# A change to a kernel

A Trainium2 kernel in raw Bass. Each change is traced through the code before it is run; then its result is given, and at the end why.

## The inputs

From the reference program:

~~~python
D_MODEL = 1024
BATCH = 1
SEQ = 1024
DEPTH = 1
CHUNK = 64
HEAD_DIM = 64
RWKV_WIDTH = D_MODEL // 2
RWKV_HEADS = RWKV_WIDTH // HEAD_DIM
ATTN_WIDTH = D_MODEL - RWKV_WIDTH
ATTN_HEADS = ATTN_WIDTH // HEAD_DIM
KV_HEADS = 2
GQA_GROUP = ATTN_HEADS // KV_HEADS
KV_WIDTH = KV_HEADS * HEAD_DIM
WINDOW = 128
WINDOW_CHUNKS = WINDOW // CHUNK
DECAY_LORA = 64
AAA_LORA = 64
GATE_LORA = 128
D_FF = -(-8 * D_MODEL // (3 * 256)) * 256
NORM_EPS = 1e-6
GN_EPS = 64e-5
L2_EPS = 1e-12
NEG_INF = -1e30
RWKV_IN_WIDTH = 3 * RWKV_WIDTH + DECAY_LORA + AAA_LORA + GATE_LORA
IN_WIDTH = RWKV_IN_WIDTH + ATTN_WIDTH + 2 * KV_WIDTH
kernel_name = "hybrid_rwkv7_swa_sink_alibi_block"
_drawn_inputs = setup_inputs
def setup_inputs(seed: int = 0) -> dict:
    key = jax.random.key(seed)
    ks = jax.random.split(key, 24)
    nrm = lambda k, shape, s: jax.random.normal(k, shape, jnp.float32) * s
    L = DEPTH
    return {
        "x": nrm(ks[0], (BATCH, SEQ, D_MODEL), 1.0),
        "norm_mix_g": 1.0 + nrm(ks[1], (L, D_MODEL), 0.02),
        "w_in": nrm(ks[2], (L, D_MODEL, IN_WIDTH), D_MODEL ** -0.5),
        "mu_shift": jax.random.uniform(ks[3], (L, RWKV_IN_WIDTH), jnp.float32),
        "w0": nrm(ks[4], (L, RWKV_WIDTH), 0.5),
        "w_up": nrm(ks[5], (L, DECAY_LORA, RWKV_WIDTH), DECAY_LORA ** -0.5),
        "a0": nrm(ks[6], (L, RWKV_WIDTH), 0.5),
        "a_up": nrm(ks[7], (L, AAA_LORA, RWKV_WIDTH), AAA_LORA ** -0.5),
        "g_up": nrm(ks[8], (L, GATE_LORA, RWKV_WIDTH), GATE_LORA ** -0.5),
        "k_k": 0.85 + nrm(ks[9], (L, RWKV_WIDTH), 0.05),
        "k_a": 1.0 + nrm(ks[10], (L, RWKV_WIDTH), 0.05),
        "r_k": nrm(ks[11], (L, RWKV_HEADS, HEAD_DIM), 0.1),
        "gn_g": 1.0 + nrm(ks[12], (L, RWKV_WIDTH), 0.02),
        "gn_b": nrm(ks[13], (L, RWKV_WIDTH), 0.02),
        "sinks": nrm(ks[14], (L, ATTN_HEADS), 1.0),
        "w_out": nrm(ks[15], (L, D_MODEL, D_MODEL), D_MODEL ** -0.5),
        "norm_ffn_g": 1.0 + nrm(ks[16], (L, D_MODEL), 0.02),
        "w_gate_up": nrm(ks[17], (L, D_MODEL, 2 * D_FF), D_MODEL ** -0.5),
        "w_down": nrm(ks[18], (L, D_FF, D_MODEL), D_FF ** -0.5),
        "norm_final_g": 1.0 + nrm(ks[19], (D_MODEL,), 0.02),
    }
def setup_inputs(seed=0):
    import zlib
    import numpy as np
    out = dict(_drawn_inputs(seed))
    spreads = {}
    factors = {'norm_mix_g': 3.053,
     'k_k': 36.311,
     'gn_g': 21.847,
     'gn_b': 21.98,
     'sinks': 25.272,
     'norm_ffn_g': 4.128,
     'norm_final_g': 8.056}
    for name, (base, spread) in spreads.items():
        noise = np.random.default_rng([zlib.crc32(name.encode()), seed]).standard_normal(out[name].shape)
        drawn = base * np.exp(spread * noise) if base else spread * noise
        out[name] = __import__('jax').numpy.asarray(drawn.astype(out[name].dtype))
    for name, factor in factors.items():
        out[name] = (out[name] * factor).astype(out[name].dtype)
    return out
~~~

## The kernel

This version passes the check below. Parts that the changes do not touch are left out, as marked.

~~~python
from contextlib import ExitStack
import numpy as np
import concourse.bass as bass
from concourse import mybir
ALU = mybir.AluOpType
ACT = mybir.ActivationFunctionType
AX_X = mybir.AxisListType.X
F32 = mybir.dt.float32
F32R = mybir.dt.float32r
U32 = mybir.dt.uint32
P = 128
T = 1024
D = 1024
NT = T // P
KD = D // P
HD = 64
H = 8
NP = H // 2
# ... lines 19 to 22 left out
FF = 2816
HALF = 512
GROUPS = [6, 8, 8]
PLAIN = 2
PAIRS = FF // P - PLAIN
BAND = 192
DECAY = float(np.exp(-0.5))
# ... lines 30 to 35 left out
R_MU, R_A0, R_KK, R_KA, R_RK, R_GG, R_GB, R_N1, R_N2, R_END = np.cumsum(
    [0, NRW, NP, NP, NP, NP, NP, NP, KD, KD]).tolist()
# ... lines 38 to 62 left out
def hybrid_block(nc, x_t, par_in, w_in, w0, w_up, a_up, g_up, sinks, w_out, w_gate_up, w_down, norm_final_g,
                 consts, bias_in, out):
    root = ExitStack()
    def sem(name):
        return root.enter_context(nc.semaphore(name))
    BASE = (nc.sbuf_base + 31) // 32 * 32
    K = 1024
    def at(name, kb, shape, dt=F32):
        return nc.alloc_sbuf_tensor_at(name, shape, dt, offset=BASE + int(kb * K))
# ... lines 72 to 74 left out
    x_dram = nc.dram_tensor("x1_scratch", (P, KD, T), F32, kind="Internal").ap()
    h_dram = nc.dram_tensor("hid_scratch", (FF // P, P, T), F32, kind="Internal").ap()
    d_i = nc.dram_tensor("inv_scratch", (64 * (16 * P + 16),), F32, kind="Internal").ap()
    with root:
# ... lines 79 to 112 left out
            def result(self, eng, job, t):
                b = self.bank_of[job]
                eng.wait_ge(full[b], self.before(job, t) + 1)
                return bank[b]
            def emptied(self, eng, job, t):
                eng.wait_ge(free[self.bank_of[job]], self.before(job, t) + 1)
            def read(self, ins, job):
                ins.then_inc(free[self.bank_of[job]], 1)
        class Order:
            def __init__(self, eng, name):
                self.eng, self.sem, self.n, self.turn, self.per = eng, sem(name), 0, 0, 0
            def __call__(self, ins):
                ins.then_inc(self.sem, 1)
                self.n += 1
                self.eng.wait_ge(self.sem, self.turn + self.n)
            def tile(self, t, per):
                assert self.per in (0, per) and (not self.per or self.n == self.origin + per)
                if not self.per:
                    self.origin, self.per = self.n, per
                self.turn, self.n = t * per, self.origin
            def leave(self, tiles):
                assert self.n == self.origin + self.per
                self.n, self.turn, self.per = self.origin + self.per * tiles, 0, 0
        cst = at("cst", 0, [P, C_END])
        par = at("par", 7.0625, [P, R_END])
# ... lines 138 to 185 left out
        S, Sn = at("S", 142, [P, NP, P]), at("Sn", 144, [P, NP, P])
# ... lines 187 to 192 left out
        LA, LV, LM, LY = (at(n, kb, [64, w]) for n, kb, w in (("LA", 197, 320), ("LV", 198.5, 320), ("LM", 200, 512),
# ... lines 194 to 196 left out
        x1 = at("x1", 72, [P, KD, T])
        RING2 = 104
        x1hi, x1lo = at("x1hi", 128, [P, KD, T], F32R), at("x1lo", 160, [P, KD, T], F32R)
        xsq = at("xsq", 192, [P, 2, T])
# ... lines 201 to 207 stand in the diff
        sum1, sum2, land_c = at("sum1", 100, [P, HALF]), at("sum2", 102, [P, HALF]), at("land_c", 100, [P, 2, HALF])
        raw_a = at("raw_a", 104, [P, 4, HALF])
        strips = at("strips", 128, [P, 4, 2, HALF])
        raw_b = at("raw_b", 160, [P, 4, 2, HALF])[:, :, 1, :]
        p1 = [strips[:, i, 1, :] for i in range(2)]
        p5, sum4 = (strips[:, i, 1, :] for i in (2, 3))
# ... lines 214 to 226 left out
        class Layer:
# ... lines 228 to 235 left out
            def load(self, sp, s, turn, tile, rows=0, first=False):
                if not first:
                    sp.wait_ge(self.ring.lo_ready, 2 * turn + (2 * self.t0 + s - 1))
                sp.dma_start(self.ring.raw[:, s, 0:self.kt, :],
                             self.view[bass.ds(tile, 1), :, rows:rows + self.kt, :].rearrange("o p k c -> (o p) k c")
                             ).then_inc(self.ring.landed[s], 16)
            def split_hi(self, act, s, turn, first=False):
                act.wait_ge(self.ring.landed[s], 16 * turn + (16 * self.t0 + 16))
                if isinstance(turn, int) and turn == self.first and self.follows is not None:
                    self.follows.J.result(act, f"{s}1", turn - 1)
                elif isinstance(turn, int) and turn == 0 and self.prev is not None:
                    self.prev.J.result(act, f"{s}1", self.prev.n - 1)
                elif not first:
                    act.wait_ge(full[self.J.bank_of[f"{s}1"]], self.J.before(f"{s}1", turn))
                act.activation(self.ring.hi[:, s, 0:self.kt, :], self.ring.raw[:, s, 0:self.kt, :], ACT.Copy
                               ).then_inc(self.ring.hi_ready, 1)
            def split_lo(self, dve, s, turn):
                dve.wait_ge(self.ring.hi_ready, 2 * turn + (2 * self.t0 + s + 1))
                dve.tensor_tensor(self.ring.lo[:, s, 0:self.kt, :], self.ring.raw[:, s, 0:self.kt, :],
                                  self.ring.hi[:, s, 0:self.kt, :].bitcast(F32), ALU.subtract
                                  ).then_inc(self.ring.lo_ready, 1)
# ... lines 257 to 273 left out
            def some(self, pe, s, half, turn, ahi, alo, ks, low, high, ready):
                if low == 0:
                    pe.wait_ge(self.ring.lo_ready, 2 * turn + (2 * self.t0 + s + 1))
                    self.J.claim(pe, f"{s}{half}", turn)
                c = slice(half * HALF, half * HALF + HALF)
                for n in range(low, high):
                    if s == half == 0:
                        ready(n)
                    for i, (wpart, apart) in enumerate(((self.ring.hi, ahi), (self.ring.hi, alo), (self.ring.lo, ahi))):
                        mm = pe.matmul(bank[self.J.bank_of[f"{s}{half}"]][:, :], wpart[:, s, ks[n], :], apart[:, ks[n], c],
                                       start=n == 0 and i == 0, stop=n == len(ks) - 1 and i == 2)
                if high == len(ks):
                    self.J.done(mm, f"{s}{half}")
# ... lines 287 to 297 left out
        ring1, ring2 = Ring("ring1", RING1), Ring("ring2", RING2)
# ... lines 299 to 391 left out
        def stage1_vector(dve):
            dve.memset(small[:, 32:33], EPS).then_inc(s_c0, 1)
            dve.wait_ge(s_par, 16)
            def low(k):
                dve.wait_ge(s_hh, k + 1)
                dve.scalar_tensor_tensor(hlo[:, k, :], xin[:, k, :], par[:, R_N1 + k:R_N1 + k + 1],
                                         hhi[:, k, :].bitcast(F32), ALU.mult, ALU.subtract).then_inc(s_hl, 1)
# ... lines 399 to 427 left out
                dve.tensor_scalar(dg[:, t, :], ident, small[:, 16 + t:17 + t], None, ALU.mult).then_inc(s_dg, 1)
            for n in range(2):
# ... lines 430 to 436 stand in the diff
        s_zd = sem("s_zd")
        s_rnx, s_tm, s_gm = sem("s4_rnx"), sem("s4_tm"), sem("s4_gm")
        s_sqr, s_nrm, s_root, s_rn, s_prod = (sem(f"s4_{n}") for n in ("sq", "nrm", "root", "rn", "prod"))
# ... lines 440 to 606 left out
        def stage2_tensor(pe):
# ... lines 608 to 616 left out
            def sums(p):
                if p == 0:
                    VT.claim(pe, "ss", 0)
                pe.wait_ge(s_sqr, p + 1)
                for t in range(NT):
                    mm = pe.matmul(bank[7][:, 8 * t + 2 * p:8 * t + 2 * p + 2], sq[:, t * P:(t + 1) * P],
                                   cst[:, C_PAIR:C_PAIR + 2], start=t == 0 and p == 0, stop=t == NT - 1 and p == NP - 1,
                                   skip_group_check=True)
                mm.then_inc(s_ssp, 1) if p < NP - 1 else VT.done(mm, "ss")
# ... lines 626 to 637 left out
            def last_turns(turn, s, half):
# ... lines 639 to 644 left out
                elif 6 <= n <= 9:
                    if n == 6:
                        pe.wait_ge(s_wd, 1)
                        pe.wait_ge(s_wup, 32)
                        pe.wait_ge(s_z2, 4)
                    decay(2 * n - 12, 2 * n - 11)
            for turn in range(nsh, NIN // 2):
# ... lines 652 to 658 stand in the diff
                 [(f"sc{p}", p) for p in range(NP)] + [("rn", 0), ("g", 7), ("bs", 1)])
# ... lines 660 to 676 left out
        def stage3_gpsimd(pool):
# ... lines 678 to 894 left out
        class Plan:
# ... lines 896 to 907 left out
            def result(self, eng, job, t):
                b, n = self.at[job, t]
                eng.wait_ge(full[b], n + 1)
                return bank[b]
            def bank(self, job, t):
                return bank[self.at[job, t][0]]
            def emptied(self, eng, job, t):
                b, n = self.at[job, t]
                eng.wait_ge(free[b], n + 1)
            def read(self, ins, job, t):
                ins.then_inc(free[self.at[job, t][0]], 1)
        def plan_cum(t):
            return [("cum0", t, 1), ("cum1", t, 7)] if t < NT else []
        def plan_next(t):
            return ([("bt", t, 0), ("kt", t, 3)] if t < NT - 1 else []) + (
                [("k2", t, 1), ("k3", t, 7)] if t < NT else [])
# ... lines 924 to 933 stand in the diff
            order5 += [("R", t, 0), ("O", t, 5), ("U", t, 2)]
            order5 += ([("S", t, 3)] if t < NT - 1 else []) + plan_k(t + 1) + plan_next(t + 1) + plan_b(t + 2)
        C = Plan(order5 + [("ot", NT - 1, 7)])
        OUT = Layer(ring2, w_out, KD, KD // 2)
        s_m, s_mlo, s_xr = sem("s_mhi"), sem("s_mlo"), sem("s_xr")
# ... lines 939 to 1244 left out
        def stage5_vector(dve):
# ... lines 1246 to 1332 left out
            for t in range(NT):
# ... lines 1334 to 1354 left out
                if not last:
# ... lines 1356 to 1358 left out
                    for e in range(2):
                        r = slice(HD * e, HD * e + HD)
                        ins = dve.tensor_tensor(Sn[r, :, r], b[r, :].rearrange("p (a n) -> p a n", a=NP)[:, :, r],
# ... lines 1362 to 1369 left out
                ins = dve.tensor_tensor(oc[:, :, :], o, mean.unsqueeze(2).to_broadcast([P, H, HD]), ALU.subtract)
# ... lines 1371 to 1382 left out
        s_x1, s_xsq, s_x1hi, s_x1lo, s_acc, s_dg2 = (sem(f"s6_{n}") for n in ("x1", "xsq", "x1hi", "x1lo", "acc", "diag"))
        N2 = Jobs([("col", 4), ("rs0", 4), ("rs1", 5)])
        N2.end(1)
        def layer_of(b):
# ... lines 1387 to 1392 stand in the diff
            C.result(sp, "y21", NT - 1)
            for s in range(2):
                OUT.load(sp, s, 0, s, first=True)
            C.result(sp, "U", NT - 1)
            sp.dma_start(x1[:, 4:8, :], x_t[:, 4:8, :]).then_inc(s_xr, 16)
            for s in range(2):
                OUT.load(sp, s, 1, 2 + s)
            for k in range(KD):
                s = k % 2
                if k + 4 < KD:
                    OUT.load(sp, s, (k + 4) // 2, k + 4)
# ... lines 1404 to 1410 stand in the diff
                    OUT.products(pe, s, turn, mhi, mlo)
        def norm2_tensor(pe):
# ... lines 1413 to 1428 left out
            return between
        def stage6_scalar(act):
# ... lines 1431 to 1436 stand in the diff
                act.wait_ge(s_mlo, KD)
                act.activation(x1hi[:, k, :], x1[:, k, :], ACT.Copy, scale=par[:, R_N2 + k:R_N2 + k + 1]).then_inc(s_x1hi, 1)
# ... lines 1439 to 1448 stand in the diff
                b = N2.result(act, f"rs{half}", 0)
                N2.read(act.activation(rsb2[:, half * HALF:(half + 1) * HALF], b[:, :], ACT.Copy), f"rs{half}")
        def stage6_vector(dve):
# ... lines 1452 to 1459 left out
            for k in range(KD):
# ... lines 1461 to 1464 left out
                for half in range(2):
# ... lines 1466 to 1469 left out
                    dve.sem_inc(s_x1, 1)
                if k >= 2:
                    add_squares(k - 1)
                dve.wait_ge(s_x1hi, k + 1)
# ... lines 1474 to 1493 stand in the diff
        gu_order, slot, place, parts = [], {}, {}, {}
        for i, j in enumerate(("p1", "p6", "p5", "p2", "p7", "p3", "p4")):
# ... lines 1496 to 1506 left out
        for n in range(PAIRS):
# ... lines 1508 to 1518 stand in the diff
            if (j, n) in parts:
                eng.wait_ge(s_part, parts[j, n] + 1)
            else:
                V.result(eng, CHAIN[j], n)
        def raw_tiles(n):
            return raw_b if n % 2 else raw_a
# ... lines 1525 to 1528 left out
        def landing(f):
            g = group_of(f)
# ... lines 1531 to 1537 stand in the diff
            return sum(landing(g)[0] == i for g in range(f))
        def stage7_sync(sp):
            for s in range(2):
                GUC.load(sp, s, 1, 1 + s * FF // P)
            def load(n):
                for s in range(2):
                    f = n + PLAIN
                    sp.dma_start(raw_tiles(n)[:, 2 * s:2 * s + 2, :],
                                 w_gate_up[f + s * FF // P, :, :, :].rearrange("p (a k) c -> p a (k c)", a=2)
                                 ).then_inc(s_raw[n % 2], 16)
# ... lines 1548 to 1559 stand in the diff
            spill(0)
            GUC.J.result(sp, "11", 1)
            load(1)
            spill(1)
            for n in range(PAIRS):
                sp.wait_ge(s_alo, place["p4", n] + 1)
                if n + 2 < PAIRS:
# ... lines 1567 to 1578 stand in the diff
            for k in range(KD - 1):
                sp.dma_start(x1[:, k, :], x_dram[:, k, :]).then_inc(s_xr2[k // 4], 16)
            spill(PAIRS - 1 + PLAIN)
            sp.wait_ge(s_hl7, GROUPS[0])
# ... lines 1583 to 1649 stand in the diff
                if j in ("p1", "p2", "p4"):
                    act.wait_ge(s_raw[n % 2], 32 * (n // 2) + 32)
                else:
                    act.wait_ge(s_sums, 4 * n + {"p5": 1, "p6": 2, "p7": 3, "p3": 4}[j])
                if n == 0:
                    act.wait_ge(s_tlo, 4)
                act.activation(ahi[:, slot[j], :], weight_part(j, n), ACT.Copy).then_inc(s_ahi, 1)
            def hidden_high(f):
                g = group_of(f)
                i, src = landing(f)
                if g == 0:
# ... lines 1661 to 1680 stand in the diff
                high(j, 0)
            def keep_p1(n):
# ... lines 1683 to 1685 left out
                act.activation(p1[n % 2], V.bank("X", n)[:, :], ACT.Copy).then_inc(s_p1, 1)
# ... lines 1687 to 1689 left out
            for n in range(PAIRS):
                more = n + 1 < PAIRS
# ... lines 1692 to 1710 stand in the diff
                    high("p3", n + 1)
# ... lines 1712 to 1715 left out
                if more:
                    if n + 2 < PAIRS:
                        high("p1", n + 2)
                    high("p4", n + 1)
                else:
# ... lines 1721 to 1737 stand in the diff
            def gate(f):
                for half, c in enumerate((lows, highs)):
                    b = GUC.J.result(dve, f"0{half}", f)
                    if f:
                        dve.wait_ge(s_sil, 2 * f - 1 + half)
                    GUC.J.read(dve.tensor_tensor(gat[half][:, :], b[:, :], rsb2[:, c], ALU.mult), f"0{half}")
# ... lines 1744 to 1760 stand in the diff
                                  ).then_inc(s_alo, 1)
            def hidden_low(f):
                g = group_of(f)
                dve.wait_ge(s_hh7, f + 1)
                hi, lo = (m[:, f - first_of[g], :].rearrange("p (a n) -> p a n", a=2) for m in HID[g])
# ... lines 1766 to 1785 stand in the diff
                dve.wait_ge(s_sil, 2 * f)
                dve.tensor_tensor(gat[1][:, :], y, p1[n % 2], ALU.add).then_inc(s_u2, 1)
# ... lines 1788 to 1795 stand in the diff
                V.emptied(dve, "X", n)
                dve.sem_inc(s_gat, 1)
                if more:
                    low("p5", n + 1)
# ... lines 1800 to 1828 stand in the diff
                    hidden_low(4)
                    hidden_low(5)
# ... lines 1831 to 1856 stand in the diff
            for s in range(2):
                GUC.products(pe, s, 1, x1hi, x1lo)
# ... lines 1859 to 1892 left out
            for gi, layer in enumerate(DN):
# ... lines 1894 to 1909 stand in the diff
                first_half_tensor(pe, 4 * s)
                DN[-1].products(pe, s, DN[-1].n - 1, *HID[-1])
        s_gf, s_sq8, s_sum, s_rms, s_inv, s_fa, s_fb, s_out = (
            sem(f"s8_{n}") for n in ("gain", "sq", "sum", "rms", "inv", "fin_a", "fin_b", "out"))
        FA = Jobs([(f"{n}", 4 + n) for n in range(4)])
        FA.end(2)
        FB = Jobs([(f"{n}", (4 + n) % 8) for n in range(NT)])
        FB.end(1)
        DNL = DN[-1]
        def by_tokens(pe, b, g, t):
            for k in range(4):
                mm = pe.transpose(b[:, k * P:(k + 1) * P], x1[:, 4 * g + k, t * P:(t + 1) * P], ident)
            return mm
        def first_half_tensor(pe, t0):
            for s in range(2):
                for h in range(2):
                    DNL.J.emptied(pe, f"{s}{h}", 1)
            for n in range(4):
                b = FA.claim(pe, f"{n}", t0 // 4)
                FA.done(by_tokens(pe, b, 0, t0 + n), f"{n}")
        def first_half_vector(dve, t0):
# ... lines 1931 to 1935 left out
        def stage8_sync(sp):
            DN[-2].J.result(sp, "11", DN[-2].n - 1)
            sp.dma_start(gfin[:, :], norm_final_g.unsqueeze(0).to_broadcast([P, D])).then_inc(s_gf, 16)
            for t in range(NT):
                sp.wait_ge(s_fa, t + 1)
                sp.wait_ge(s_fb, t + 1)
                sp.dma_start(out[0, t * P:(t + 1) * P, :], fin[:, t, :]).then_inc(s_out, 16)
            sp.wait_ge(s_out, 16 * NT)
        def stage8_tensor(pe):
            for s in range(2):
                for h in range(2):
                    DNL.J.emptied(pe, f"{s}{h}", DNL.n - 1)
            for t in range(NT):
                b = FB.claim(pe, f"{t}", 0)
                FB.done(by_tokens(pe, b, 1, t), f"{t}")
        def stage8_scalar(act):
# ... lines 1952 to 1971 left out
        def stage8_vector(dve):
            for n in range(2):
# ... lines 1974 to 1979 left out
                for t in range(4 * n, 4 * n + 4):
# ... lines 1981 to 1984 left out
                    dve.sem_inc(s_fb, 1)
        with nc.Block() as block:
            @block.sync
            def _(sp):
                for stage in (stage1_sync, stage2_sync, stage3_sync, stage5_sync, stage6_sync, stage7_sync, stage8_sync):
# ... lines 1990 to 1996 stand in the diff
                for stage in (stage1_tensor, stage2_tensor, stage3_tensor, stage5_tensor, stage6_tensor, stage7_tensor,
# ... lines 1998 to 2009 left out
def by_tiles(w):
    rows, cols = w.shape
    return np.ascontiguousarray(w.reshape(rows // P, P, cols // P, P).transpose(2, 1, 0, 3))
def packed(inputs):
    a = {name: np.asarray(v) for name, v in inputs.items()}
    rows = [a[n][0].reshape(-1, P) for n in ("mu_shift", "a0", "k_k", "k_a", "r_k", "gn_g", "gn_b", "norm_mix_g",
# ... lines 2016 to 2022 left out
def kernel(**inputs):
# ... lines 2024 to 2028 left out
    given.update(consts=constants(), alibi=alibi())
    for name, a in given.items():
        arrays[f"in_{name}"] = a
        args.append(nc.dram_tensor(f"in_{name}", a.shape, mybir.dt.from_np(a.dtype), kind="ExternalInput").ap())
    args.append(nc.dram_tensor("out_0", (1, T, D), F32, kind="ExternalOutput").ap())
# ... lines 2034 to 2036 left out
~~~

## The check

Each version is built for the chip and then run in the instruction-level simulator with its race detector on. The run must end, and the outputs must be finite and agree with the reference within bounds. A version can fail by a data race, a semaphore race, a deadlock, NaN or inf, wrong values, a read of memory that it has not written, or a refusal by the build. The simulator fills memory that was never written with NaN and refuses most reads of bytes that still belong to an earlier tile.

## Change 1, to the kernel above

~~~diff
--- before.py
+++ after.py
@@ -201,7 +201,8 @@
         dg2 = at("dg2", 192, [P, NT, P])
         rsb2 = at("rsb2", 200, [P, T])
         rms2 = small[:, 48:56]
-        sil, hid, land = at("sil", 192, [P, T]), at("hid", 196, [P, T]), at("land", 192, [P, 3, T])
+        sil, land = at("sil", 192, [P, T]), at("land", 192, [P, 2, T])
+        hid = [at("hid0", 124, [P, T]), at("hid1", 196, [P, T])]
         gat = [at("gat0", 5.0625, [P, HALF]), at("gat1", 204, [P, HALF])]
         thi, tlo = at("thi", 8, [P, 4, 4, HALF], F32R), at("tlo", 40, [P, 4, 4, HALF], F32R)
         ahi, alo = at("ahi", 72, [P, 7, HALF], F32R), at("alo", 86, [P, 7, HALF], F32R)
@@ -430,7 +431,7 @@
                 b = JR.result(dve, f"rs{n}", 0)
                 JR.read(dve.tensor_copy(rsb[:, n * HALF:(n + 1) * HALF], b[:, :]), f"rs{n}")
             JR.emptied(dve, "rs1", 0)
-        s_shift, s_praw, s_att, s_z2, s_ks = sem("s_shift"), sem("s_praw"), sem("s_att"), sem("s_z2"), sem("s_ks")
+        s_shift, s_att, s_z2, s_ks = sem("s_shift"), sem("s_att"), sem("s_z2"), sem("s_ks")
         s_wd, s_gd, s_ssp = sem("s_wd"), sem("s_gd"), sem("s_ssp")
         s_aup, s_wup, s_gup, s_sgo, s_vd = sem("s_aup"), sem("s_wup"), sem("s_gup"), sem("s_sgo"), sem("s_vd")
         s_sgd = [sem("s_sgd0"), sem("s_sgd1")]
@@ -652,7 +653,7 @@
                 for s in range(2):
                     IN.products(pe, s, turn, hhi, hlo, after=lambda half: last_turns(turn, s, half))
         s_bias, s_snk, s_zp = sem("s_bias"), sem("s_snk"), sem("s_zp")
-        s_q, s_st, s_sc, s_mx, s_pe, s_pn, s_pv = (sem(f"s3_{n}") for n in ("q", "v", "sc", "mx", "exp", "norm", "pv"))
+        s_q, s_st, s_mx, s_pe, s_pn, s_pv = (sem(f"s3_{n}") for n in ("q", "v", "mx", "exp", "norm", "pv"))
         B = Jobs([(f"a{n}", (4 + n) % 8) for n in range(8)])
         B.end(1)
         A = Jobs([(f"pt{p}", 4 + p % 2) for p in range(NP)] + [("pv", 6)],
@@ -924,10 +925,10 @@
         def plan_k(t):
             return [("k0", t, 4), ("k1", t, 6)] if t < NT else []
         def plan_b(t):
-            return [("b0", t, 4), ("b1", t, 6), ("b2", t, 1), ("b3", t, 7)] if t < NT else []
+            return [("b0", t, 4), ("b1", t, 6), ("b2", t, 2), ("b3", t, 5)] if t < NT else []
         order5 = plan_cum(0) + plan_b(0) + plan_cum(1) + plan_k(0) + plan_next(0) + plan_b(1)
         for t in range(NT):
-            order5 += [("xa0", t, 2), ("xa1", t, 5), ("t10", t, 0), ("t11", t, 6), ("y10", t, 4), ("y11", t, 5)]
+            order5 += [("xa0", t, 1), ("xa1", t, 7), ("t10", t, 0), ("t11", t, 6), ("y10", t, 4), ("y11", t, 5)]
             order5 += [("ot", t - 1, 7)] if t else []
             order5 += [("x10", t, 2), ("x11", t, 3)] + plan_cum(t + 2)
             order5 += [("t20", t, 0), ("t21", t, 6), ("y20", t, 4), ("y21", t, 5)]
@@ -1387,6 +1388,20 @@
             return OUT if b < KD else following[0]
         def turn_of(b):
             return b % KD // 2
+        def moved_high(act, i, n, strip):
+            act.wait_ge(s_tb, n)
+            act.activation(thi[:, i, :, :], strip, ACT.Copy).then_inc(s_thi, 1)
+        def moved_low(dve, i, n, strip):
+            dve.wait_ge(s_thi, n)
+            dve.tensor_tensor(tlo[:, i, :, :], strip, thi[:, i, :, :].bitcast(F32), ALU.subtract).then_inc(s_tlo, 1)
+        def block_sums(dve, k0, k1):
+            a, b = x1[:, k0:k1, 0:HALF], x1[:, k0:k1, HALF:T]
+            c, d = x1[:, 4 + k0:4 + k1, 0:HALF], x1[:, 4 + k0:4 + k1, HALF:T]
+            dve.wait_ge(s_xscale, 4 + k1)
+            dve.tensor_tensor(b, d, b, ALU.subtract).then_inc(s_tb, 1)
+            dve.tensor_tensor(d, d, a, ALU.subtract).then_inc(s_tb, 1)
+            dve.wait_ge(s_tb, 6 if k0 else 3)
+            dve.tensor_tensor(c, c, d, ALU.subtract).then_inc(s_tb, 1)
         def stage6_sync(sp):
             C.result(sp, "b3", NT - 1)
             sp.dma_start(x1[:, 0:4, :], x_t[:, 0:4, :]).then_inc(s_xr, 16)
@@ -1404,7 +1419,7 @@
                 elif k + 4 < KD + 2:
                     GUC.load(sp, s, 0, s * FF // P)
                 sp.wait_ge(s_x1, 2 * k + 2)
-                sp.dma_start(x_dram[:, k, :], x1[:, k, :]).then_inc(s_xs[k // 4], 16)
+                sp.dma_start(x_dram[:, k, :], x1[:, k, :]).then_inc(s_xs[k], 16)
         def stage6_tensor(pe):
             for turn in range(1, OUT.n):
                 for s in range(2):
@@ -1431,6 +1446,10 @@
             act.wait_ge(s_mix, NT)
             for n in range(4, KD):
                 mix_high(act, n)
+            def scaled(k):
+                act.wait_ge(s_xs[k], 16)
+                act.wait_ge(s_x1lo, k + 1)
+                act.activation(x1[:, k, :], x1[:, k, :], ACT.Copy, scale=par[:, R_N2 + k:R_N2 + k + 1]).then_inc(s_xscale, 1)
             for k in range(KD):
                 layer_of(k + 2).split_hi(act, k % 2, turn_of(k + 2))
                 act.wait_ge(s_x1, 2 * k + 2)
@@ -1439,10 +1458,12 @@
                 if k >= 2:
                     act.wait_ge(s_acc, k - 1)
                 act.activation(xsq[:, k % 2, :], x1[:, k, :], ACT.Square).then_inc(s_xsq, 1)
-            for k in range(KD):
-                act.wait_ge(s_xs[k // 4], 64)
-                act.wait_ge(s_x1lo, k + 1)
-                act.activation(x1[:, k, :], x1[:, k, :], ACT.Copy, scale=par[:, R_N2 + k:R_N2 + k + 1]).then_inc(s_xscale, 1)
+                if k >= 2:
+                    scaled(k - 2)
+            scaled(KD - 2)
+            OUT.J.result(act, "11", OUT.n - 1)
+            moved_high(act, 1, 1, x1[:, 0:4, 0:HALF])
+            scaled(KD - 1)
             b = N2.result(act, "col", 0)
             N2.read(act.activation(rms2, b[:, 0:NT], ACT.Sqrt, bias=small[:, 32:33], scale=1.0 / D), "col")
             for half in range(2):
@@ -1474,20 +1495,28 @@
                 dve.scalar_tensor_tensor(x1lo[:, k, :], x1[:, k, :], par[:, R_N2 + k:R_N2 + k + 1],
                                          x1hi[:, k, :].bitcast(F32), ALU.mult, ALU.subtract).then_inc(s_x1lo, 1)
             add_squares(KD - 1)
+            dve.wait_ge(s_xscale, 4)
+            dve.tensor_tensor(x1[:, 0:4, 0:HALF], x1[:, 0:4, HALF:T], x1[:, 0:4, 0:HALF], ALU.subtract).then_inc(s_tb, 1)
+            dve.wait_ge(s_tb, 1)
+            block_sums(dve, 0, 3)
+            moved_low(dve, 1, 1, x1[:, 0:4, 0:HALF])
             N2.emptied(dve, "col", 0)
             dve.reciprocal(rms2, rms2).then_inc(s_dg2, 1)
             dve.wait_ge(s_dg2, 1)
             dve.wait_ge(s_acc, KD - 1)
             for t in range(NT):
                 dve.tensor_scalar(dg2[:, t, :], ident, rms2[:, t:t + 1], None, ALU.mult).then_inc(s_dg2, 1)
-        s_gat, s_sil, s_hida, s_hidb, s_spill, s_hh7, s_hl7 = (
-            sem(f"s7_{n}") for n in ("gat", "sil", "hid_a", "hid_b", "spill", "hh", "hl"))
-        s_xs, s_xscale, s_tb, s_thi, s_tlo = [sem("s7_x1spill0"), sem("s7_x1spill1")], sem("s7_x1scaled"), sem("s7_tb"), sem(
-            "s7_thi"), sem("s7_tlo")
+            block_sums(dve, 3, 4)
+        s_gat, s_sil, s_hida, s_hidb, s_hh7, s_hl7 = (
+            sem(f"s7_{n}") for n in ("gat", "sil", "hid_a", "hid_b", "hh", "hl"))
+        s_spill = [sem("s7_spill0"), sem("s7_spill1")]
+        s_xs, s_xscale = [sem(f"s7_x1spill{i}") for i in range(KD)], sem("s7_x1scaled")
+        s_tb, s_thi, s_tlo = (sem(f"s7_{n}") for n in ("tb", "thi", "tlo"))
         s_raw, s_sums, s_ahi, s_alo, s_part = [sem("s7_raw0"), sem("s7_raw1")], sem("s7_sums"), sem("s7_ahi"), sem(
             "s7_alo"), sem("s7_part")
-        s_p1, s_p5, s_u2, s_u3, s_c22 = (sem(f"s7_{n}") for n in ("p1", "p5", "u2", "u3", "c22"))
-        s_land = [sem(f"s7_land{i}") for i in range(6)]
+        s_p1, s_p5, s_u2, s_u3 = (sem(f"s7_{n}") for n in ("p1", "p5", "u2", "u3"))
+        s_c22, s_added = sem("s7_c22"), sem("s7_added")
+        s_land = [sem(f"s7_land{i}") for i in range(5)]
         s_xr2 = [sem("s7_x1back0"), sem("s7_x1back1")]
         GUC = Layer(ring2, w_gate_up, KD, PLAIN, prev=OUT)
         following = {0: GUC}
@@ -1508,11 +1537,18 @@
             gu_order += [(name, n, b + 4 * (n % 2 == 0)) for b, name in enumerate(("X", "Y", "Z"))]
         V = Plan(gu_order)
         CHAIN = {"p1": "X", "p2": "X", "p6": "Y", "p7": "Y", "p4": "Y", "p5": "Z", "p3": "Z"}
-        DN, f0 = [], 0
-        for gi, G in enumerate(GROUPS):
-            DN.append(Layer(ring2, w_down, G, KD // 2, banks=(0, 1, 2, 3) if gi else (4, 5, 6, 7), prev=DN[-1] if gi else GUC))
+        DN0 = Layer(ring2, w_down, GROUPS[0], 1, banks=(4, 5, 6, 7), prev=GUC)
+        DN = [Layer(ring2, w_down, GROUPS[0], KD // 2 - 1, DN0)]
+        for G in GROUPS[1:]:
+            DN.append(Layer(ring2, w_down, G, KD // 2, prev=DN[-1]))
         first_of = [sum(GROUPS[:gi]) for gi in range(len(GROUPS) + 1)]
         HID = [(mhi, mlo), (x1hi, x1lo), (mhi, mlo)]
+        def hid_of(f):
+            return hid[1] if f < PLAIN else hid[f % 2]
+        def down(gi, turn):
+            return DN0 if gi == turn == 0 else DN[gi]
+        def spilled(eng, f):
+            eng.wait_ge(s_spill[f % 2], 16 * (f // 2) + 16)
         def group_of(f):
             return next(gi for gi in range(len(GROUPS)) if f < first_of[gi + 1])
         def product_done(eng, j, n):
@@ -1531,7 +1567,7 @@
             if g == 0:
                 i = f % 3
                 return i, (land_c[:, :, :] if i == 2 else raw_b[:, 2 * i:2 * i + 2, :])
-            i = (f - first_of[1]) % 3
+            i = (f - first_of[1]) % 2
             return 3 + i, land[:, i, :].rearrange("p (a n) -> p a n", a=2)
         def landed_before(f):
             i = landing(f)[0]
@@ -1548,12 +1584,12 @@
             def spill(f):
                 sp.wait_ge(s_hida, f + 1)
                 sp.wait_ge(s_hidb, f + 1)
-                sp.dma_start(h_dram[f, :, :], hid[:, :]).then_inc(s_spill, 16)
+                sp.dma_start(h_dram[f, :, :], hid_of(f)[:, :]).then_inc(s_spill[f % 2], 16)
             def land_hidden(f):
                 i, dst = landing(f)
-                sp.wait_ge(s_spill, 16 * f + 16)
+                spilled(sp, f)
                 if landed_before(f):
-                    sp.wait_ge(s_hl7, f - 2)
+                    sp.wait_ge(s_hl7, f - (2 if group_of(f) == 0 else 1))
                 sp.dma_start(dst, h_dram[f, :, :].rearrange("p (a n) -> p a n", a=2)).then_inc(s_land[i], 16)
             sp.wait_ge(ring2.lo_ready, 2 * (GUC.t0 + 1) + 2)
             load(0)
@@ -1567,12 +1603,12 @@
                     load(n + 2)
                 elif n + 1 < PAIRS:
                     for s in range(2):
-                        DN[0].load(sp, s, 0, s, rows=0)
-                else:
+                        DN0.load(sp, s, 0, s, rows=0)
+                if n:
+                    spill(n - 1 + PLAIN)
+                if n + 1 == PAIRS:
                     for f in range(3):
                         land_hidden(f)
-                if n:
-                    spill(n - 1 + PLAIN)
             for f in range(3, GROUPS[0]):
                 land_hidden(f)
             V.result(sp, "Y", PAIRS - 1)
@@ -1583,67 +1619,24 @@
             sp.dma_start(x1[:, KD - 1, :], x_dram[:, KD - 1, :]).then_inc(s_xr2[1], 16)
             for gi, layer in enumerate(DN):
                 more = gi + 1 < len(DN)
-                for turn in range(layer.n):
+                for turn in range(KD // 2):
                     for s in range(2):
-                        if turn + 1 < layer.n:
+                        if turn + 1 < KD // 2:
                             layer.load(sp, s, turn + 1, 2 * (turn + 1) + s, rows=first_of[gi])
                         elif more:
                             DN[gi + 1].load(sp, s, 0, s, rows=first_of[gi + 1])
                     if more:
                         f = first_of[gi + 1]
                         if gi == 0 and turn == 0:
-                            sp.wait_ge(s_spill, 16 * FF // P)
-                        for i in range(2 * turn + 3 if turn else 0, min(2 * turn + 5, GROUPS[gi + 1])):
+                            spilled(sp, FF // P - 1)
+                        for i in range(2 * turn + 2 if turn else 0, min(2 * turn + 4, GROUPS[gi + 1])):
                             land_hidden(f + i)
-        def stage7_gpsimd(pool):
-            a, b, c, d = x1[:, 0:4, 0:HALF], x1[:, 0:4, HALF:T], x1[:, 4:8, 0:HALF], x1[:, 4:8, HALF:T]
-            pool.wait_ge(s_xscale, 4)
-            pool.tensor_tensor(a, b, a, ALU.subtract).then_inc(s_tb, 1)
-            pool.wait_ge(s_xscale, KD)
-            pool.wait_ge(s_tb, 1)
-            pool.tensor_tensor(b, d, b, ALU.subtract).then_inc(s_tb, 1)
-            pool.wait_ge(s_tb, 2)
-            pool.tensor_tensor(d, d, a, ALU.subtract).then_inc(s_tb, 1)
-            pool.wait_ge(s_tb, 3)
-            pool.tensor_tensor(c, c, d, ALU.subtract).then_inc(s_tb, 1)
-            def sums(n):
-                r = raw_tiles(n)
-                pool.wait_ge(s_raw[n % 2], 32 * (n // 2) + 32)
-                if n:
-                    pool.wait_ge(s_alo, place["p3", n - 1] + 1)
-                else:
-                    pool.wait_ge(s_tlo, 4)
-                pool.tensor_tensor(sum1[:, :], r[:, 2, :], r[:, 3, :], ALU.add).then_inc(s_sums, 1)
-                pool.wait_ge(s_sums, 4 * n + 1)
-                pool.tensor_tensor(sum2[:, :], sum1[:, :], r[:, 0, :], ALU.subtract).then_inc(s_sums, 1)
-                pool.tensor_tensor(r[:, 2, :], r[:, 0, :], r[:, 2, :], ALU.subtract).then_inc(s_sums, 1)
-                if n == 0:
-                    GUC.J.result(pool, "11", 1)
-                pool.wait_ge(s_sums, 4 * n + 2)
-                pool.tensor_tensor(sum4, r[:, 1, :], sum2[:, :], ALU.subtract).then_inc(s_sums, 1)
-            high = slice(HALF, T)
-            sums(0)
-            sums(1)
-            for n in range(PAIRS):
-                pool.wait_ge(s_u3, n + 1)
-                pool.wait_ge(s_p5, n + 1)
-                pool.tensor_tensor(hid[:, high], hid[:, high], p5, ALU.add).then_inc(s_c22, 1)
-                pool.wait_ge(s_c22, 2 * n + 1)
-                pool.tensor_tensor(hid[:, high], hid[:, high], rsb2[:, high], ALU.mult).then_inc(s_c22, 1)
-                pool.wait_ge(s_c22, 2 * n + 2)
-                pool.wait_ge(s_sil, 2 * (n + PLAIN) + 2)
-                pool.tensor_tensor(hid[:, high], hid[:, high], sil[:, high], ALU.mult).then_inc(s_hidb, 1)
-                if n + 2 < PAIRS:
-                    sums(n + 2)
         def stage7_scalar(act):
             def silu(f, half):
                 act.wait_ge(s_gat, 2 * f + half + 1)
                 if f:
                     act.wait_ge(s_hidb if half else s_hida, f)
                 act.activation(sil[:, half * HALF:(half + 1) * HALF], gat[half][:, :], ACT.Silu).then_inc(s_sil, 1)
-            def moved_high(i, n, strip):
-                act.wait_ge(s_tb, n)
-                act.activation(thi[:, i, :, :], strip, ACT.Copy).then_inc(s_thi, 1)
             def high(j, n):
                 if n:
                     product_done(act, j, n - 1)
@@ -1661,20 +1654,19 @@
                     product_done(act, ("p6", "p5", "p7")[f // 2], PAIRS - 1)
                 elif f == first_of[1]:
                     act.wait_ge(s_hl7, GROUPS[0])
-                    act.wait_ge(s_spill, 16 * FF // P)
+                    spilled(act, FF // P - 1)
                 elif f == first_of[2]:
                     DN[0].J.result(act, "11", DN[0].n - 1)
                 act.wait_ge(s_land[i], 16 * landed_before(f) + 16)
                 act.activation(HID[g][0][:, f - first_of[g], :].rearrange("p (a n) -> p a n", a=2), src, ACT.Copy
                                ).then_inc(s_hh7, 1)
+            moved_high(act, 0, 6, x1[:, 4:8, HALF:T])
             for half in range(2):
                 silu(0, half)
             GUC.split_hi(act, 0, 1)
-            moved_high(1, 1, x1[:, 0:4, 0:HALF])
-            moved_high(2, 2, x1[:, 0:4, HALF:T])
+            moved_high(act, 2, 5, x1[:, 0:4, HALF:T])
             GUC.split_hi(act, 1, 1)
-            moved_high(0, 3, x1[:, 4:8, HALF:T])
-            moved_high(3, 4, x1[:, 4:8, 0:HALF])
+            moved_high(act, 3, 7, x1[:, 4:8, 0:HALF])
             for half in range(2):
                 silu(1, half)
             for j in ("p1", "p6", "p5", "p2", "p7", "p3"):
@@ -1692,19 +1684,19 @@
                 if more:
                     high("p6", n + 1)
                 else:
-                    DN[0].split_hi(act, 0, 0)
+                    DN0.split_hi(act, 0, 0)
                     hidden_high(0)
                     hidden_high(1)
                 product_done(act, "p5", n)
                 if n:
-                    act.wait_ge(s_c22, 2 * n - 1)
+                    act.wait_ge(s_c22, n)
                 act.activation(p5, V.bank("Z", n)[:, :], ACT.Copy).then_inc(s_p5, 1)
                 if more:
                     high("p5", n + 1)
                     high("p2", n + 1)
                 else:
                     hidden_high(2)
-                    DN[0].split_hi(act, 1, 0)
+                    DN0.split_hi(act, 1, 0)
                 silu(n + PLAIN, 0)
                 if more:
                     high("p7", n + 1)
@@ -1721,17 +1713,16 @@
                     hidden_high(4)
                     hidden_high(5)
             for gi, layer in enumerate(DN):
-                for turn in range(layer.n):
+                for turn in range(KD // 2):
                     if gi + 1 < len(DN):
                         for i in range(2 * turn, 2 * turn + 2):
                             hidden_high(first_of[gi + 1] + i)
                     for s in range(2):
-                        if turn + 1 < layer.n:
+                        if turn + 1 < KD // 2:
                             layer.split_hi(act, s, turn + 1)
                         elif gi + 1 < len(DN):
                             DN[gi + 1].split_hi(act, s, 0)
         def stage7_vector(dve):
-            order = Order(dve, "gu_order")
             N2.emptied(dve, "rs0", 0)
             N2.emptied(dve, "rs1", 0)
             lows, highs = slice(0, HALF), slice(HALF, T)
@@ -1744,17 +1735,25 @@
                     GUC.J.emptied(dve, f"0{half}", f)
                     dve.sem_inc(s_gat, 1)
             def up_(f):
+                if f:
+                    spilled(dve, f - 1)
                 for half, c in enumerate((lows, highs)):
                     b = GUC.J.result(dve, f"1{half}", f)
-                    if f:
-                        dve.wait_ge(s_spill, 16 * f)
-                    GUC.J.read(dve.tensor_tensor(hid[:, c], b[:, :], rsb2[:, c], ALU.mult), f"1{half}")
+                    dve.wait_ge(s_sil, 2 * f + half + 1)
+                    GUC.J.read(dve.tensor_tensor(hid_of(f)[:, c], b[:, :], sil[:, c], ALU.mult), f"1{half}")
                     GUC.J.emptied(dve, f"1{half}", f)
-                    dve.wait_ge(s_sil, 2 * f + half + 1)
-                    dve.tensor_tensor(hid[:, c], hid[:, c], sil[:, c], ALU.mult).then_inc(s_hidb if half else s_hida, 1)
-            def moved_low(i, n, strip):
-                dve.wait_ge(s_thi, n)
-                dve.tensor_tensor(tlo[:, i, :, :], strip, thi[:, i, :, :].bitcast(F32), ALU.subtract).then_inc(s_tlo, 1)
+                    dve.sem_inc(s_hidb if half else s_hida, 1)
+            def sums(n, second):
+                r = raw_tiles(n)
+                dve.wait_ge(s_raw[n % 2], 32 * (n // 2) + 32)
+                if second:
+                    dve.tensor_tensor(r[:, 2, :], r[:, 0, :], r[:, 2, :], ALU.subtract).then_inc(s_sums, 1)
+                    dve.tensor_tensor(sum4, r[:, 1, :], sum2[:, :], ALU.subtract).then_inc(s_sums, 1)
+                else:
+                    dve.tensor_tensor(sum1[:, :], r[:, 2, :], r[:, 3, :], ALU.add).then_inc(s_sums, 1)
+                    dve.wait_ge(s_sums, 4 * n + 1)
+                    dve.tensor_tensor(sum2[:, :], sum1[:, :], r[:, 0, :], ALU.subtract).then_inc(s_sums, 1)
+                    dve.wait_ge(s_sums, 4 * n + 2)
             def low(j, n):
                 dve.wait_ge(s_ahi, place[j, n] + 1)
                 dve.tensor_tensor(alo[:, slot[j], :], weight_part(j, n), ahi[:, slot[j], :].bitcast(F32), ALU.subtract
@@ -1766,20 +1765,25 @@
                 dve.tensor_tensor(lo, landing(f)[1], hi.bitcast(F32), ALU.subtract).then_inc(s_hl7, 1)
             gate(0)
             GUC.split_lo(dve, 0, 1)
-            moved_low(1, 1, x1[:, 0:4, 0:HALF])
-            moved_low(2, 2, x1[:, 0:4, HALF:T])
+            moved_low(dve, 0, 2, x1[:, 4:8, HALF:T])
             up_(0)
+            moved_low(dve, 2, 3, x1[:, 0:4, HALF:T])
             GUC.split_lo(dve, 1, 1)
-            moved_low(0, 3, x1[:, 4:8, HALF:T])
-            moved_low(3, 4, x1[:, 4:8, 0:HALF])
+            moved_low(dve, 3, 4, x1[:, 4:8, 0:HALF])
+            dve.wait_ge(s_tlo, 4)
+            sums(0, False)
             gate(1)
-            for j in ("p1", "p6", "p5", "p2", "p7"):
+            for j in ("p1", "p6", "p5", "p2"):
                 low(j, 0)
             up_(1)
+            sums(0, True)
+            low("p7", 0)
             low("p3", 0)
             low("p1", 1)
+            sums(1, False)
             for n in range(PAIRS):
                 f, more = n + PLAIN, n + 1 < PAIRS
+                h = hid_of(f)
                 x, y, z = (V.bank(name, n)[:, :] for name in ("X", "Y", "Z"))
                 product_done(dve, "p6", n)
                 dve.wait_ge(s_p1, n + 1)
@@ -1788,8 +1792,9 @@
                 low("p4", n)
                 if more:
                     low("p6", n + 1)
+                    sums(n + 1, True)
                 else:
-                    DN[0].split_lo(dve, 0, 0)
+                    DN0.split_lo(dve, 0, 0)
                     hidden_low(0)
                 product_done(dve, "p2", n)
                 V.read(dve.tensor_tensor(gat[0][:, :], x, rsb2[:, lows], ALU.mult), "X", n)
@@ -1800,29 +1805,38 @@
                 else:
                     hidden_low(1)
                 product_done(dve, "p7", n)
-                dve.wait_ge(s_spill, 16 * f)
-                dve.tensor_tensor(hid[:, highs], y, p1[n % 2], ALU.add).then_inc(s_u3, 1)
+                if f > PLAIN:
+                    spilled(dve, f - 2)
+                dve.tensor_tensor(h[:, highs], y, p1[n % 2], ALU.add).then_inc(s_u3, 1)
                 if more:
                     low("p2", n + 1)
-                else:
+                dve.wait_ge(s_u3, n + 1)
+                dve.wait_ge(s_p5, n + 1)
+                dve.tensor_tensor(h[:, highs], h[:, highs], p5, ALU.add).then_inc(s_c22, 1)
+                if not more:
                     hidden_low(2)
                 product_done(dve, "p3", n)
                 dve.wait_ge(s_u2, n + 1)
                 V.read(dve.tensor_tensor(gat[1][:, :], z, gat[1][:, :], ALU.add), "Z", n)
+                if more:
+                    low("p7", n + 1)
                 V.emptied(dve, "Z", n)
                 dve.tensor_tensor(gat[1][:, :], gat[1][:, :], rsb2[:, highs], ALU.mult).then_inc(s_gat, 1)
                 if more:
-                    low("p7", n + 1)
                     low("p3", n + 1)
                 else:
-                    DN[0].split_lo(dve, 1, 0)
+                    spilled(dve, f - 1)
+                    DN0.split_lo(dve, 1, 0)
                     hidden_low(3)
+                if n + 2 < PAIRS:
+                    sums(n + 2, False)
                 product_done(dve, "p4", n)
-                V.read(dve.tensor_tensor(hid[:, lows], y, p1[n % 2], ALU.add), "Y", n)
+                V.read(dve.tensor_tensor(h[:, lows], y, p1[n % 2], ALU.add), "Y", n)
+                dve.wait_ge(s_sil, 2 * f + 2)
+                dve.wait_ge(s_c22, n + 1)
+                dve.tensor_tensor(h[:, highs], h[:, highs], sil[:, highs], ALU.mult).then_inc(s_hidb, 1)
                 V.emptied(dve, "Y", n)
-                order(dve.tensor_tensor(hid[:, lows], hid[:, lows], rsb2[:, lows], ALU.mult))
-                dve.wait_ge(s_sil, 2 * f + 1)
-                dve.tensor_tensor(hid[:, lows], hid[:, lows], sil[:, lows], ALU.mult).then_inc(s_hida, 1)
+                dve.tensor_tensor(h[:, lows], h[:, lows], sil[:, lows], ALU.mult).then_inc(s_hida, 1)
                 if n + 2 < PAIRS:
                     low("p1", n + 2)
                 elif not more:
@@ -1831,26 +1845,30 @@
             def add(layer, s, turn):
                 for half in range(2):
                     b = layer.J.result(dve, f"{s}{half}", turn)
-                    v = x1[:, 2 * turn + s, half * HALF:(half + 1) * HALF]
-                    layer.J.read(dve.tensor_tensor(v, b[:, :], v, ALU.add), f"{s}{half}")
-            for gi, layer in enumerate(DN):
+                    c = slice(half * HALF, (half + 1) * HALF)
+                    v, tmp = x1[:, 2 * turn + s, c], gat[half][:, :]
+                    layer.J.read(dve.tensor_tensor(tmp, b[:, :], rsb2[:, c], ALU.mult), f"{s}{half}")
+                    layer.J.emptied(dve, f"{s}{half}", turn)
+                    ins = dve.tensor_tensor(v, tmp, v, ALU.add)
+                    ins.then_inc(s_added, 1)
+            for gi in range(len(DN)):
                 last = gi + 1 == len(DN)
-                for turn in range(layer.n):
+                for turn in range(KD // 2):
+                    layer = down(gi, turn)
                     if not last:
                         for i in range(2 * turn, 2 * turn + 2):
                             hidden_low(first_of[gi + 1] + i)
                     if gi == 0 and turn % 2 == 0:
                         dve.wait_ge(s_xr2[turn // 2], 64)
                     for s in range(2):
-                        if turn + 1 < layer.n:
-                            layer.split_lo(dve, s, turn + 1)
+                        if turn + 1 < KD // 2:
+                            DN[gi].split_lo(dve, s, turn + 1)
                         elif last:
                             first_half_vector(dve, 4 * s)
                         else:
                             DN[gi + 1].split_lo(dve, s, 0)
                         if gi:
-                            for half in range(2):
-                                DN[gi - 1].J.emptied(dve, f"{s}{half}", turn)
+                            dve.wait_ge(s_added, 2 * KD * (gi - 1) + 4 * turn + 2 * s + 2)
                         add(layer, s, turn)
         def stage7_tensor(pe):
             GUC.products_late(pe, 0, x1hi, x1lo, lambda k: pe.wait_ge(s_x1lo, k + 1), norm2_tensor(pe))
@@ -1894,16 +1912,15 @@
                 hi, lo = HID[gi]
                 def ready(k):
                     pe.wait_ge(s_hl7, first_of[gi] + k + 1)
-                last = gi + 1 == len(DN)
                 if gi == 0:
                     for k in range(layer.kt):
                         for s in range(2):
                             for half in range(2):
-                                layer.some(pe, s, half, 0, hi, lo, range(layer.kt), k, k + 1, ready)
+                                DN0.some(pe, s, half, 0, hi, lo, range(layer.kt), k, k + 1, ready)
                 else:
                     for s in range(2):
                         layer.products(pe, s, 0, hi, lo, ready if s == 0 else None)
-                for turn in range(1, layer.n - last):
+                for turn in range(1, KD // 2 - (gi + 1 == len(DN))):
                     for s in range(2):
                         layer.products(pe, s, turn, hi, lo)
             for s in range(2):
@@ -1990,7 +2007,7 @@
                     stage(sp)
             @block.gpsimd
             def _(pool):
-                for stage in (stage2_gpsimd, stage3_gpsimd, stage5_gpsimd, stage7_gpsimd):
+                for stage in (stage2_gpsimd, stage3_gpsimd, stage5_gpsimd):
                     stage(pool)
             @block.tensor
             def _(pe):
~~~

### Trace

1. Hunks in order.
 - `land` shrinks to [P,2,T] (192 to 200 KB). `hid` becomes hid0 at 124 and hid1 at 196.
 - `s_praw` and the "sc" name go.
 - stage-5 plan banks move for b2, b3, xa0, xa1.
 - helpers `moved_high`, `moved_low`, `block_sums` appear.
 - `s_xs` is one semaphore per k, and `scaled` moves into the stage-6 loop.
 - DVE takes the block sums.
 - `s_spill` splits by parity, `s_added` is new, `s_land` has 5.
 - DN0 (1 turn, banks 4 to 7) precedes DN[0] (KD//2-1 turns).
 - sync spills, landings and loops change.
 - `stage7_gpsimd` goes, and its sums and hid products move to DVE.
 - rsb2 leaves the up path and enters `add` through `gat`.
 - `stage7_tensor` uses DN0.some.
 - the gpsimd stage list shrinks.

2. Stage-5 banks. xa0/xa1 go to banks 1 and 7, b2/b3 to 2 and 5. `Plan` derives its counts from `order5`, and sync waits on C.result by name, so waits follow the new banks. The issue order on the engines is in omitted lines. Nothing printed contradicts the plan, so this stays open but weak.

3. `s_tb` values. The first subtraction gives 1. block_sums(0,3) gives 2 (b) and 3 (d), waits for 3, then gives 4 (c). block_sums(3,4) gives 5, 6, waits for 6, then gives 7. Readers wait for strip 1 at 1, strip 0 (d) at 6, strip 2 (b) at 5, strip 3 (c) at 7. All match the last write of each strip. The DVE waits on `s_xscale` are 4, 7 and 8; ACT reaches 7 with `scaled(KD - 2)` before its own wait for `s_tb` 1, and reaches 8 after moved_high(1). No cycle. moved_low waits for thi 1, 2, 3, 4 in the order 1, 0, 2, 3, which is ACT's order.

4. Does scaling in place disturb a store? `act.wait_ge(s_xs[k], 16)` waits for exactly that k's full DMA count, and `s_x1lo` k+1 covers DVE's read. Closed by those two lines.

5. hid0 at 124 to 128 KB. RING2 = 104, and a two-slot raw buffer is 8 KB; the ring's own layout is left out, but with raw, hi, lo consecutive hid0 covers lo slot 1. Its first write is h for f=2 after product_done("p7",0), later than GUC's products on the in-order PE. Its last holder is f=20. `spilled(dve, f - 1)` at f=21 waits for s_spill[0] of 16*10+16 = 176 before `DN0.split_lo(dve, 1, 0)`. The bytes have been stored by then.

6. Spill ordering. At n, DVE waits for spill f-2 = n, issued by sync in trip n-1 once alo of p4 for n-1 is up. At n=19 DVE needs spill 20, which sync issues after s_alo(p4,19), already raised by DVE earlier in that trip. hidden_low(0) needs landing 0, which sync issues after spill 20; spill 20 needs hida 21, raised at the end of n=18. No cycle.

7. Sums on DVE. sums(0,False) needs raw 0, loaded after both GUC turn-1 split_lo; these precede it. It writes 100 to 104 KB inside x1, after `dve.wait_ge(s_tlo, 4)`. sums(0,True) writes sum4 over x1hi, after up_(1) has waited for GUC "11" turn 1. In trip n, sums(n+1,True) reads sum2 before sums(n+2,False) replaces it, and the lows of p5 and p6 for n+1 stand between. raw for n+2 is loaded after p4's alo of n. For ACT, p7 at 4n+3 and p3 at 4n+4 agree with the increments: sum1, sum2, r2, sum4.

8. High half of h: u3 is awaited, then `p5` is added (c22), and `dve.wait_ge(s_c22, n + 1)` precedes the sil product. Low half: V.emptied(Y) lies between writer and reader. The missing rsb2 factor reappears in `add`, in the plain turns also, so values stay consistent, since the per-token factor commutes with the down product.

9. Landing. i runs over 2 slots; `s_hl7` at f-1 means item f-2 has been split. Turn 0 lands items 0 to 3, turn 1 lands 4 and 5, turn 2 lands 6 and 7. `land` ends at 200 KB, clear of rsb2 at 200 to 204, which `add` now reads.

10. DN0 and DN[0]. The fifth positional argument of Layer is left out. The printed `split_hi` has a branch `turn == self.first and self.follows is not None`, waiting on the follower's turn-1, which fits DN[0] running turns 1 to 3 after DN0's turn 0. The stored `n` and the counts cannot be checked here.

11. The new `add`. `layer.J.read(dve.tensor_tensor(tmp, b[:, :], rsb2[:, c], ALU.mult), ...)` raises `free` of the bank. After `J.emptied`, `ins = dve.tensor_tensor(v, tmp, v, ALU.add)` writes x1 and raises only `s_added`. Previously the write of x1 was itself the J.read. DVE's own wait for gi=1, turn 0, s=0 is 2, and for gi=2, turn 3, s=1 it is 16+12+2+2 = 32; both cover the earlier add to that block.

12. Who else reads x1 on the strength of `free`? `first_half_tensor` waits for `DNL.J.emptied(pe, f"{s}{h}", 1)`, then transposes x1[:,0:4]. For t0=0 it reads columns 0 to 511. The half-0 add of block 3 precedes on DVE the half-1 multiply whose increment is awaited, and that queue is strict FIFO. For t0=4 it reads columns 512 up, but PE has meanwhile issued DNL's s=0 products of the last turn, whose claim of bank "00" needs DVE's turn-2 multiply, issued after the turn-1 add. Both are ordered at least by DVE's queue.

13. The tail: `stage8_tensor` waits for `DNL.J.emptied(pe, f"{s}{h}", DNL.n - 1)`, then `by_tokens(pe, b, 1, t)` reads x1[:,4:8]. The final DVE sequence for block 7, half 1 is: multiply into gat[1], free of "11" raised, DVE's wait, then the add into x1[:,7,512:1024], s_added 48. PE is released by the multiply and never waits for s_added. For t=4..7 it reads x1[:,7,512:1024].

14. Could a bank claim order it? FB t=4..7 take banks 0 to 3, whose last readers are DNL's multiplies; t=0..3 take 4 to 7, whose readers are the FA evacuations, issued before the last adds. Neither follows the final add. Both functions are printed whole, and neither names `s_added`. The Trainium skill's overview says engines run independently and synchronize only through semaphores, so nothing orders this write and read.

15. Weighing. The tail race holds on every schedule, because no semaphore chain links the last add to PE's transposes at t=4..7. Timing may hide wrong values, since four transposes come before, but the race detector judges order. The open places (the Layer signature, the stage-5 issue order) are unseen and show no fault. The forecast is a data race on x1 between VectorE's last add and TensorE's transposes.

Verdict before the run: it fails with a data race (chance of passing: 8 in 100).

### Result

The version failed with a data race.

~~~text
RaceCondition: Single-core race (core 0)
READ(x1_117) without proper synchronization with prior op WRITE(x1_117) which is DVE instruction #1270, but this READ is only synchronized with DVE instructions through #1269.
Prior Instruction I-12303 : DVE TensorTensor wait:S[bank_free3]>=58 out=[dt.float32@x1_117_set+7680:[[8192, 128], [1, 512]]] in=[dt.float32@gat1_128_set:[[512, 128], [1, 512]], dt.float32@x1_117_set+7680:[[8192, 128], [1, 512]]] op=AluOpType.add  update:S[s7_added]++1
Current Instruction I-7717 :  PE Matmult out=[dt.float32@bank0_set+384:[[512, 128], [1, 128]]] in=[dt.float32@cst_49_set:[[1288, 128], [1, 128]], dt.float32@x1_117_set+7680:[[8192, 128], [1, 128]]] start_tensor_calc=True stop_tensor_calc=True is_transpose=True tile_size=(128, 128) tile_position=(0, 0)  update:S[bank_full0]++1
~~~

## Trying a fix

Step 13 found it: DVE #1270 is the last `add` at +7680; I-7717 reads there for t = 4, ordered only through #1269, the multiply. A wait for all 48 `s_added` supplies the order. `first_half_tensor`, ordered only through neighbouring instructions, gets its own count, 40.

~~~diff
--- before.py
+++ after.py
@@ -1939,4 +1939,5 @@
             return mm
         def first_half_tensor(pe, t0):
+            pe.wait_ge(s_added, 2 * KD * (len(DN) - 1) + KD)
             for s in range(2):
                 for h in range(2):
@@ -1960,4 +1961,5 @@
             sp.wait_ge(s_out, 16 * NT)
         def stage8_tensor(pe):
+            pe.wait_ge(s_added, 2 * KD * len(DN))
             for s in range(2):
                 for h in range(2):
~~~

The final add raises `s_added` to 48, so the stage-8 transposes follow every write of `x1`. The count 40 covers blocks 0 to 3 in the last group, and later increments come from the same DVE queue. No cycle: PE has issued the products those adds need before either wait. What remains is a hidden fault, such as a stage-8 tile placed over `rsb2` or `gat`, whose layout is partly unseen; passing is likely. Chance of passing: 87 in 100.

The patched version passed the check.

The run confirms the tail wait: the race is gone and nothing else failed; the patched version was not run on a chip. The wait for 48 cures the fault. The two waits were not run apart, but a count of 40 cannot cover the last add. By step 12 the order on `x1` that the wait for 40 gives was there already, so it is not needed. For the first call it also covers the half-1 add of block 3, which those transposes do not read. The kept `emptied` waits add no needed order on `x1`. The change is kept whole.

## Why change 1 failed

The message's rule decides: an engine is ordered after the compute instruction whose increment it awaited and the compute instructions earlier in that queue ("through #1269"), not after the next one. The Trainium skill's overview agrees that engines synchronize only through semaphores. Before the change the add itself carried `J.read`, so an empty bank also meant that x1 was written. A chip lacks the order too. Nineteen transposes precede the reader in `stage8_tensor`, so whether stale bytes would be read depends on timing (not run).

The trace in hindsight. Steps 11, 13 and 14 decided it and hold.

Step 7 is false at "the lows of p5 and p6 for n+1 stand between": `low("p6", n + 1)` is issued before `sums(n+1, True)`. It does no harm, since it still precedes the overwrite of sum2.

Step 6 is inexact for n=1: sync issues `spill(1)` before its loop, not in trip 0, and without a wait for p4's alo. It does no harm, since the spill is only issued earlier.

Step 15 is false at "four transposes come before": t=0..3 issue 16, and t=4 three more before k=3, so 19.

Step 10 is misworded at "the follower's turn-1": `self.follows` names the layer that is followed. It does no harm.

Steps 2, 5 and 10 rested partly on left-out lines (stage-5 order, ring layout, the Layer signature). The patched version leaves those parts as they are and passes, so these doubts cause no failure of the check.

To carry over. When an accumulation is split so that the bank release moves from the SBUF write to an earlier instruction, list every wait on that release and check whether its waiter reads or overwrites the SBUF result with no other order after the write, the last block above all, where no later release covers the final write.
